# A change to a kernel

A Trainium2 kernel in raw Bass. Each change is traced through the code before it is run; then its result is given, and at the end why.

## The inputs

From the reference program:

~~~python
D_MODEL = 1024
BATCH = 1
SEQ = 512
DEPTH = 2
DEC_BATCH = 8
DEC_SEQ = 1
PAST_LEN = 2048
PAGE_SIZE = 128
N_HEADS = 8
N_KV_HEADS = 2
KV_GROUP = N_HEADS // N_KV_HEADS
ATTN_WIDTH = D_MODEL // 2
HEAD_DIM = ATTN_WIDTH // N_HEADS
ROPE_THETA = 500000.0
N_IDX_HEADS = 8
IDX_DIM = 64
TOPK_MAX = 256
Q_BLOCK = 128
POOL_WINDOWS = (2, 4, 8, 16)
N_POOL_GROUPS = len(POOL_WINDOWS)
POOL_WIDTH = D_MODEL - ATTN_WIDTH
POOL_GROUP_DIM = POOL_WIDTH // N_POOL_GROUPS
POOL_BUF = max(POOL_WINDOWS) - 1
D_FF = 2816
CONV_WIDTH = 3
RMS_EPS = 1e-6
SPLIT_SIZES = (ATTN_WIDTH, N_KV_HEADS * HEAD_DIM, N_KV_HEADS * HEAD_DIM,
               N_IDX_HEADS * IDX_DIM, IDX_DIM, N_IDX_HEADS, POOL_WIDTH)
IN_WIDTH = sum(SPLIT_SIZES)
kernel_name = "hymba_dsa_pool_convffn_step"
_drawn_inputs = setup_inputs
def setup_inputs(seed: int = 0) -> dict:
    key = jax.random.key(seed)
    ks = jax.random.split(key, 24)
    n_pages = PAST_LEN // PAGE_SIZE
    n_phys = (DEC_BATCH * n_pages * 5) // 4
    f32 = jnp.float32
    nrm = lambda k, shape, s=1.0: jax.random.normal(k, shape, f32) * s
    gain = lambda k: 1.0 + 0.05 * jax.random.normal(k, (DEPTH, D_MODEL), f32)
    page_table = jax.random.permutation(ks[7], n_phys)[:DEC_BATCH * n_pages].reshape(DEC_BATCH, n_pages).astype(jnp.int32)
    return {
        'x_prompt': nrm(ks[0], (BATCH, SEQ, D_MODEL)),
        'x_sample': nrm(ks[1], (DEC_BATCH, DEC_SEQ, D_MODEL)),
        'cache_k': nrm(ks[2], (DEPTH, n_phys, PAGE_SIZE, N_KV_HEADS, HEAD_DIM)),
        'cache_v': nrm(ks[3], (DEPTH, n_phys, PAGE_SIZE, N_KV_HEADS, HEAD_DIM)),
        'cache_idx_k': nrm(ks[4], (DEPTH, n_phys, PAGE_SIZE, IDX_DIM)),
        'state_pool': nrm(ks[5], (DEPTH, DEC_BATCH, POOL_BUF, POOL_WIDTH)),
        'state_conv': nrm(ks[6], (DEPTH, DEC_BATCH, CONV_WIDTH - 1, D_FF)),
        'page_table': page_table,
        'g_pre_mix': gain(ks[8]),
        'w_in': nrm(ks[9], (DEPTH, D_MODEL, IN_WIDTH), D_MODEL ** -0.5),
        'w_pool': nrm(ks[10], (DEPTH, N_POOL_GROUPS, POOL_GROUP_DIM, POOL_GROUP_DIM), POOL_GROUP_DIM ** -0.5),
        'pool_scale': 1.0 + 0.1 * nrm(ks[11], (DEPTH, POOL_WIDTH)),
        'w_out': nrm(ks[12], (DEPTH, D_MODEL, D_MODEL), D_MODEL ** -0.5),
        'g_post_mix': gain(ks[13]),
        'g_pre_ffn': gain(ks[14]),
        'w_gate': nrm(ks[15], (DEPTH, D_MODEL, D_FF), D_MODEL ** -0.5),
        'w_val': nrm(ks[16], (DEPTH, D_MODEL, D_FF), D_MODEL ** -0.5),
        'conv_w': nrm(ks[17], (DEPTH, CONV_WIDTH, D_FF), 0.5),
        'conv_b': nrm(ks[18], (DEPTH, D_FF), 0.02),
        'w_down': nrm(ks[19], (DEPTH, D_FF, D_MODEL), D_FF ** -0.5),
        'g_post_ffn': gain(ks[20]),
    }
def setup_inputs(seed=0):
    import zlib
    import numpy as np
    out = dict(_drawn_inputs(seed))
    spreads = {}
    factors = {'conv_b': 2.801}
    for name, (base, spread) in spreads.items():
        noise = np.random.default_rng([zlib.crc32(name.encode()), seed]).standard_normal(out[name].shape)
        drawn = base * np.exp(spread * noise) if base else spread * noise
        out[name] = __import__('jax').numpy.asarray(drawn.astype(out[name].dtype))
    for name, factor in factors.items():
        out[name] = (out[name] * factor).astype(out[name].dtype)
    return out
~~~

## The kernel

This version passes the check below. Parts that the changes do not touch are left out, as marked.

~~~python
from contextlib import ExitStack
import numpy as np
import concourse.bass as bass
from concourse import mybir
F32 = mybir.dt.float32
BF16 = mybir.dt.bfloat16
F32R = mybir.dt.float32r
I32 = mybir.dt.int32
ALU = mybir.AluOpType
ACT = mybir.ActivationFunctionType
AX = mybir.AxisListType
P = 128
D_MODEL, SEQ, DEPTH, NB = 1024, 512, 2, 8
PAST, PAGE = 2048, 128
N_PHYS = 160
N_HEADS, HD = 8, 64
TOPK_P, TOPK_S = 128, 256
WINDOWS = (2, 4, 8, 16)
POOL_BUF = 15
# ... lines 20 to 24 left out
NF = D_FF // P
TOK = SEQ + NB
HT = TOK // 2
# ... lines 28 to 30 left out
KVW = 328
NEG = -3.0e38
TAKEN = -3.3e38
KEYS_BEFORE = {1: 0, 2: 256, 3: 640}
# ... lines 35 to 45 left out
def constants():
    c = np.zeros((P, NCONST), np.float32)
    def put(name, a, rows=P):
        lo, hi = CO[name]
# ... lines 50 to 68 left out
    for t in range(5):
        rows = P if t < 4 else NB
# ... lines 71 to 96 left out
    lo, hi = CO["bits"]
    c.view(np.int32)[:, lo:hi] = 0
    for r in range(PAIRS):
        for i in range(3):
            c.view(np.int32)[:, lo + 3 * r + i] = (i + 1) << 2 * (PAIRS - 1 - r)
    c.view(np.int32)[:, lo + 3 * PAIRS] = 1 << 2 * PAIRS
# ... lines 103 to 110 left out
C_DN = C_GV + NF
CHUNKS = C_DN + KD
def dmas_before(c):
    return c // 2 + 1
# ... lines 115 to 124 stand in the diff
def build(nc, A, O, scratch, pages):
    ctx = ExitStack()
    class Signal:
        def __init__(self, name, per, first=0):
            self.sem, self.per, self.first = ctx.enter_context(nc.semaphore(name)), per, first
        def __call__(self, rnd, n):
            return self.sem, rnd * self.per + (n + self.first)
# ... lines 132 to 141 left out
    with ctx:
        place = {}
        def sb(name, shape, dt=F32):
            place[name] = -(-nc.sbuf_base // 32) * 32
            return ctx.enter_context(nc.sbuf_tensor(name, shape, dt))
# ... lines 147 to 149 left out
        def const(name, rows=P):
            lo, hi = CO[name]
            return C[0:rows, lo:hi]
        ident, ones = const("ident"), const("ones")
# ... lines 154 to 157 left out
        yR = sb("yR", [P, NF * TOK])
# ... lines 159 to 163 left out
        NAT = sb("NAT", [P, 5, KVW])
        kid = sb("kid", [P, 5, 2, HD])
        kT = sb("kT", [P, TOK])
        kiT = sb("kiT", [P, TOK])
        WI = sb("WI", [P, 5, 8])
        QQ = sb("QQ", [P, 8 * TOK])
        qiT = QQ[:, 0:4 * TOK].rearrange("p (k t) -> p k t", k=4)
        qT = QQ[:, 4 * TOK:].rearrange("p (k t) -> p k t", k=4)
# ... lines 172 to 174 left out
        SQ = sb("SQ", [P, 4, TOK])
# ... lines 176 to 180 left out
        sc2 = SQ[:, 1, 0:P]
        pT2 = SQ[:, 1, P:2 * P].rearrange("p (t c) -> p t c", t=2)
# ... lines 183 to 211 left out
        YH = [tile_of(n, a) for n, tiles in (("NAT", range(3)), ("kid", range(1)), ("kT", range(1)), ("kiT", range(1)),
                                             ("SEL", range(6)), ("hT", range(8)), ("SQ", range(2, 4))) for a in tiles]
        S, S2, J, J2 = (yR[:, 6144 + 129 * i:6273 + 129 * i] for i in range(4))
        SA, PA = (yR[0:64, 6660 + 257 * i:6917 + 257 * i] for i in range(2))
        posI = yR[:, 7686:8070].bitcast(I32).rearrange("p (a c) -> p a c", a=3)
        IK = yR[:, 0:64 * P].rearrange("p (b j r) -> p b j r", b=NB, j=NPP)
        KVG = yR[:, 0:16 * 256].rearrange("p (j d) -> p j d", j=16)
        KTS = yR[:, 4096:6144].rearrange("p (j d) -> p j d", j=16)
        DIFF = yR[:, 8192:8192 + 4 * TOK].rearrange("p (g t) -> p g t", g=4)
        cosR, sinR = (yR[:, a:a + TOK] for a in (10272, 10272 + TOK))
        OA = yR[:, 0:1024].bitcast(BF16).rearrange("p (c i) -> p c i", i=16)
        OB = yR[:, 1024:3072].bitcast(BF16).rearrange("p (c w i) -> p c w i", w=2, i=16)
# ... lines 224 to 226 left out
        RS = moR[:, 0:1024]
        qM = yR[:, 8192:8192 + 9 * P]
        qMs = qM.rearrange("p (b s) -> p b s", b=NB)[:, :, 0:16]
        spread = yR[:, 9344:9344 + P + 2 * (NPP - 1)]
# ... lines 231 to 236 stand in the diff
        part_of = sb("part_of", [P, PAGE_PARTS], I32)
        phys = sb("phys", [P, NB, NPG])
        base = sb("base", [P, 1])
        qb = sb("qb", [P, NB, 8])
# ... lines 241 to 248 left out
        unread = [yR[:, 3072 + 129 * i:3201 + 129 * i] for i in range(3)]
# ... lines 250 to 255 left out
        pn = sb("pn", [8, 64])
        ps = ctx.enter_context(nc.psum_tensor("ps", [P, 8, 512], F32))
# ... lines 258 to 308 left out
        rope_done = Signal("rope_done", 8)
        dot_mm = Signal("dot_mm", 24)
        dot_relu = Signal("dot_relu", 24)
        dot_acc = Signal("dot_acc", 24)
# ... lines 313 to 335 left out
        kg_in = Signal("kg_in", 16 * 16)
        tables = Signal("tables", 0)
        sums_ready = Signal("sums_ready", 9)
        edge_done = Signal("edge_done", 12)
# ... lines 340 to 348 stand in the diff
        pv_mm = Signal("pv_mm", UNITS)
# ... lines 350 to 357 stand in the diff
        sp_mm = Signal("sp_mm", 1)
        sp_ev = Signal("sp_ev", 2)
        so_mm = Signal("so_mm", 1)
# ... lines 361 to 369 left out
        dve_step = Steps("dve_step", DVE_STEPS)
        passed = {e.engine: Signal(f"passed{i}", 0) for i, e in
                  enumerate((nc.sync, nc.gpsimd, nc.tensor, nc.scalar, nc.vector))}
# ... lines 373 to 384 left out
        def wait_alone(eng, sem, value):
            eng.wait_ge(sem, value)
            eng.sem_inc(passed[eng.engine].sem, 1)
# ... lines 388 to 390 left out
        def _(sp):
# ... lines 392 to 406 left out
            def layer(l):
# ... lines 408 to 465 left out
                sp.dma_start(O["pool_rows"][l], XPb[:, :, SEQ:SEQ + POOL_BUF]).then_inc(out_sync.sem, 16)
# ... lines 467 to 509 left out
        def _(gp):
            kv_rows = A["kv_rows"].rearrange("l n c -> (l n) c")
            def cos_part(l, j):
                wait_alone(gp, *evac(l, Q_T - 4 + j + 1))
                wait_alone(gp, *rope_done(l, max(j - 1, 4)))
                nc.gpsimd.tensor_tensor(QC[:, j % 2, :], QZ[:, j % 2, :], cosR, ALU.mult
                                        ).then_inc(qc_ready.sem, 1)
            def pooled(l, g):
                w = WINDOWS[g]
                res = (LA[:, 0], LB[:, 0], LA[:, 2], LB[:, 2])[g]
                edge = const("edge")[:, POOL_BUF * g:POOL_BUF * (g + 1)]
                nc.gpsimd.tensor_tensor(res[:, 15:30], res[:, 15:30], edge, ALU.mult).then_inc(edge_done.sem, 1)
                wait_alone(gp, *edge_done(l, 3 * g + 1))
                nc.gpsimd.tensor_scalar(res[:, 15:527], res[:, 15:527], 1.0 / w, None, ALU.mult
                                        ).then_inc(edge_done.sem, 1)
                nc.gpsimd.tensor_scalar(DIFF[:, g, SEQ:TOK], XS[:, g, :], 1.0 / w - 1.0, None, ALU.mult
                                        ).then_inc(edge_done.sem, 1)
                wait_alone(gp, *edge_done(l, 3 * g + 3))
                nc.gpsimd.tensor_tensor(DIFF[:, g, 0:SEQ], res[:, 15:527], XPb[:, g, 15:527], ALU.subtract
                                        ).then_inc(diff_ready.sem, 1)
                nc.gpsimd.tensor_tensor(DIFF[:, g, SEQ:TOK], DIFF[:, g, SEQ:TOK], prevs_all[:, l, 8 * g:8 * g + 8],
                                        ALU.add).then_inc(diff_ready.sem, 1)
            def add_updates(l, at):
                for k in range(KD):
                    wait_alone(gp, *upd(l, at + k + 1))
# ... lines 535 to 537 left out
            def layer(l):
                if l == 0:
                    gp.wait_ge(page_ids.sem, 16)
                else:
                    wait_alone(gp, *x_ready(l, KD))
# ... lines 543 to 546 left out
                for q in range(PAGE_PARTS):
                    wait_alone(gp, *part_rows(l, q + 1))
                    if q >= 2:
                        wait_alone(gp, *pages_out[q - 2](l, 16))
# ... lines 551 to 553 left out
                if l:
                    wait_alone(gp, *tile_done(l, 0))
                nc.gpsimd.memset(qM, 0.0).then_inc(qm_zero.sem, 1)
                wait_alone(gp, *rstd_ready(l, 1))
                for j in range(4):
                    wait_alone(gp, *evac(l, XP_T + j + 1))
                    nc.gpsimd.tensor_tensor(XPb[:, j, POOL_BUF:], XPb[:, j, POOL_BUF:], rstd[:, 0:SEQ], ALU.mult
                                            ).then_inc(sums_ready.sem, 1)
                nc.gpsimd.tensor_tensor(XS[:, :, :], XS[:, :, :],
                                        rstd[:, SEQ:TOK].unsqueeze(1).broadcast_to([P, 4, NB]), ALU.mult
                                        ).then_inc(sums_ready.sem, 1)
                wait_alone(gp, *sums_ready(l, 5))
                wait_alone(gp, *sT_mm(l, 1))
                for q in range(2, PAGE_PARTS):
                    wait_alone(gp, *pages_out[q](l, 16))
                nc.gpsimd.tensor_tensor(LA[:, :, 1:527], XPb[:, :, 1:527], XPb[:, :, 0:526], ALU.add
                                        ).then_inc(sums_ready.sem, 1)
                wait_alone(gp, *sums_ready(l, 6))
                nc.gpsimd.tensor_tensor(LB[:, :, 3:527], LA[:, 1:4, 3:527], LA[:, 1:4, 1:525], ALU.add
                                        ).then_inc(sums_ready.sem, 1)
                wait_alone(gp, *sums_ready(l, 7))
                nc.gpsimd.tensor_tensor(LA[:, 2:4, 7:527], LB[:, 1:3, 7:527], LB[:, 1:3, 3:523], ALU.add
                                        ).then_inc(sums_ready.sem, 1)
                wait_alone(gp, *sums_ready(l, 8))
                nc.gpsimd.tensor_tensor(LB[:, 2, 15:527], LA[:, 3, 15:527], LA[:, 3, 7:519], ALU.add
                                        ).then_inc(sums_ready.sem, 1)
                for j in range(4, 8):
                    cos_part(l, j)
# ... lines 582 to 589 stand in the diff
                wait_alone(gp, *list_out(l, 16))
                gp.dma_start(IDX[:, :, :], scratch.rearrange("b (p t) -> p b t", t=2)).then_inc(list_in.sem, 16)
                wait_alone(gp, *list_in(l, 16))
                for j in range(2 * NB):
                    nc.gpsimd.indirect_dma_start(
                        KVG[:, j, :], None, kv_rows,
                        bass.IndirectOffsetOnAxis(ap=IDX[:, j // 2, j % 2:j % 2 + 1], axis=0)).then_inc(kg_in.sem, 16)
                add_updates(l, 0)
                def conv_kept(i, u):
                    wait_alone(gp, *gate_ev(l, i + 1))
                    out = CVO[:, i:i + 1, :] if isinstance(i, int) else CVO[:, bass.ds(i, 1), :]
                    nc.gpsimd.tensor_copy(out, G[:, u:u + 1, 512:522]).then_inc(co_ev.sem, 1)
                with gp.Fori(0, NF // 2) as r:
# ... lines 603 to 608 left out
        def _(pe):
            pe.sem_inc(tile_done.sem, 1)
            mm, turn = nc.tensor.matmul, nc.tensor.transpose
            pe.wait_ge(norm_in.sem, 32)
            def state_sums():
                pe.wait_ge(const_in.sem, 32)
                pe.wait_ge(prev_in.sem, 32)
                rows = NB * POOL_BUF
# ... lines 617 to 627 left out
            def along_tokens(l, n):
                pe.wait_ge(*col_ready(l, n + 1))
                for t in range(5):
                    a, b = t * P, min(t * P + P, TOK)
                    for f in range(2):
                        lo, hi = max(a, f * HT), min(b, (f + 1) * HT)
# ... lines 634 to 658 left out
            def layer(l):
# ... lines 660 to 692 left out
                for j in range(4):
# ... lines 694 to 697 left out
                    if j == 1:
# ... lines 699 to 709 left out
                        turn(ps[:, 7, 8:8 + NB], NAT[0:NB, 4, 0:P], ident[0:NB, 0:NB]).then_inc(kt_mm.sem, 1)
# ... lines 711 to 714 left out
                pe.wait_ge(*rope_done(l, 4))
                mm(ps[:, 6, 0:32], const("swap"), qiT[:, 0:4, SEQ:TOK], start=True, stop=True
                   ).then_inc(qib_mm.sem, 1)
                mm(ps[:, 7, 0:8], const("ofrow", 8), WI[0:8, 4, :], start=True, stop=True).then_inc(qib_mm.sem, 1)
# ... lines 719 to 744 left out
                def count(s):
                    def go():
                        wait_alone(pe, *cnt_ready(l, s + 1))
                        if s in (23 - SCORED, 24 - SCORED):
                            pe.wait_ge(*dot_relu(l, 24))
                        n = 1 if s < 2 else 3
                        mm(ps[:, count_bank(s), 300:300 + n], const("same"), tallies[s % 2][:, 0:n],
                           start=True, stop=True).then_inc(cnt_mm.sem, 1)
                    return go
                def pick_a():
                    wait_alone(pe, *pick_ready(l, 2))
                    mm(ps[:, 4, 304:305], const("same"), cntA, start=True, stop=True).then_inc(pick_mm.sem, 1)
                    mm(ps[:, 4, 305:306], const("below"), cntB, start=True, stop=True).then_inc(pick_mm.sem, 1)
                def pick_b():
                    wait_alone(pe, *pick_ready(l, 3))
                    mm(ps[:, 4, 306:307], const("below"), cntA, start=True, stop=True).then_inc(pick_mm.sem, 1)
                    mm(ps[0:64, 4, 307:308], const("newto"), J[:, 128:129], start=True, stop=True
                       ).then_inc(pick_mm.sem, 1)
                def pick_c():
                    wait_alone(pe, *pick_ready(l, 4))
                    turn(ps[:, 5, 0:P], S2[:, 0:P], ident).then_inc(pos_mm.sem, 1)
                counts = [count(s) for s in range(COUNTS)] + [pick_a, pick_b, pick_c]
                for d in range(24):
                    t, h = 1 + d // 8, d % 8
                    if d == 0:
                        pe.wait_ge(*rope_done(l, 4))
# ... lines 771 to 775 left out
                    rows = slice(64 * (h % 2), 64 * (h % 2) + 64)
                    mm(ps[:, 4 + d % 2, 0:P * (t + 1)], qiT[rows, h // 2, t * P:(t + 1) * P],
                       kiT[rows, 0:P * (t + 1)], start=True, stop=True).then_inc(dot_mm.sem, 1)
# ... lines 779 to 801 left out
                def pool_tiles():
# ... lines 803 to 815 left out
                def pick_d():
                    wait_alone(pe, *hot_ready(l, 1))
                    for b in range(NB):
                        for j in range(NPG):
                            c = NPG * b + j
                            last = mm(ps[0:16, 3, 256 + 32 * b:288 + 32 * b], OA[:, c, :],
# ... lines 822 to 824 left out
                def keys_turned(q):
# ... lines 826 to 828 left out
                    for i in range(4):
                        last = turn(ps[:, 3, i * P:(i + 1) * P], KVG[:, 4 * q + i, 0:P], ident)
                    last.then_inc(ks_mm.sem, 1)
                def sample_scores():
# ... lines 833 to 846 stand in the diff
                def sample_probs_turned():
                    wait_alone(pe, *sp_ready(l, 2))
# ... lines 849 to 866 stand in the diff
                    rows = slice(64 * (h // 4), 64 * (h // 4) + 64)
                    if t == 0:
                        pe.wait_ge(*rope_done(l, 5 + h % 4))
                    if i == 0:
# ... lines 871 to 878 stand in the diff
                    if i == 1:
                        wait_alone(pe, *pos_used(l, 1))
                    elif i >= 2:
                        pe.wait_ge(*pt_ev(l, i - 1))
                    for kt in range(t + 1):
                        last = turn(ps[:, 4 + i % 2, kt * P:(kt + 1) * P], ARP[i % 4][:, kt * P:(kt + 1) * P], ident)
                    last.then_inc(pt_mm.sem, 1)
                def values(i):
                    t = i // N_HEADS
                    n, j = divmod(HEADS[i % N_HEADS], 4)
                    pe.wait_ge(*pt_ev(l, i + 1))
                    if i % N_HEADS == 0 and t >= 2:
                        pe.wait_ge(*pms_ev(l, 1))
                        pe.wait_ge(*o_ev(l, t - 1))
                    for kt in range(t + 1):
                        last = mm(ps[64 * n:64 * n + 64, 6 + t % 2, j * P:(j + 1) * P],
                                  NAT[:, kt, 200 + 64 * n:264 + 64 * n], ART[:, i % 2, kt * P:(kt + 1) * P],
                                  start=(kt == 0), stop=(kt == t))
                    last.then_inc(pv_mm.sem, 1)
                for i in range(UNITS + 3):
                    if i < UNITS:
# ... lines 900 to 906 left out
                pe.wait_ge(*neg_max(l, UNITS))
# ... lines 908 to 962 left out
                                     lambda k: YH[k], lambda k: tile_of("yR", k), NF, there)
# ... lines 964 to 968 left out
        def _(act):
            for signal in (evac, so_ev):
                act.sem_inc(signal.sem, 1)
            def copy(out, in_):
                return nc.scalar.activation(out, in_, ACT.Copy)
# ... lines 974 to 976 left out
            def rstd_copied(l, n):
                act.wait_ge(*row_mm(l, n + 1))
                copy(halves(rstd[:, :]), ps[:, 4:6, 0:HT]).then_inc(rstd_ready.sem, 1)
# ... lines 980 to 983 left out
            def h_and_squares(l, n, gain_of, h, signal):
                for k in range(KD):
# ... lines 986 to 989 left out
                    nc.scalar.activation(h(k), xT[:, k, :], ACT.Copy, scale=gain_of(k)).then_inc(signal.sem, 1)
                    square_free(l, n, k)
                    nc.scalar.activation(squares_at(n, k), xT[:, k, :], ACT.Square).then_inc(sq_ready.sem, 1)
            def upper(out, in_, signal):
                copy(out, in_).then_inc(signal.sem, 1)
# ... lines 995 to 999 left out
            def layer(l):
# ... lines 1001 to 1017 left out
                def q_copy(j, g):
# ... lines 1019 to 1022 left out
                    copy(halves(QZ[:, j % 2, :]), main(g)).then_inc(evac.sem, 1)
# ... lines 1024 to 1030 left out
                copy(kiT[:, 0:SEQ], ps[:, 4, :]).then_inc(kt_ev.sem, 1)
                act.wait_ge(*kt_mm(l, 2))
                copy(kT[:, 0:SEQ], ps[:, 5, :]).then_inc(kt_ev.sem, 1)
                act.wait_ge(*kt_mm(l, 3))
                copy(kiT[:, SEQ:TOK], ps[:, 7, 0:NB]).then_inc(kt_ev.sem, 1)
                copy(kT[:, SEQ:TOK], ps[:, 7, 8:8 + NB]).then_inc(kt_ev.sem, 1)
                q_copy(2, QI_T + 2)
                q_copy(3, QI_T + 3)
                def xp_copy(j):
# ... lines 1040 to 1043 left out
                    copy(XS[:, j, :], X[:, 1, SEQ - HT:HT]).then_inc(evac.sem, 1)
# ... lines 1045 to 1047 left out
                lo, hi = slice(0, 64), slice(64, 128)
# ... lines 1049 to 1051 left out
                copy(low[:, 0], qiT[lo, :, SEQ:TOK]).then_inc(qib_ev.sem, 1)
                copy(low[:, 1], swapped[lo]).then_inc(qib_ev.sem, 1)
                copy(high[:, 1], qiT[hi, :, SEQ:TOK]).then_inc(qib_ev.sem, 1)
                copy(high[:, 0], swapped[hi]).then_inc(qib_ev.sem, 1)
                xp_copy(0)
                for d in range(24):
                    n = P * (2 + d // 8)
                    act.wait_ge(*dot_mm(l, d + 1))
                    if d >= 4:
                        act.wait_ge(*dot_acc(l, d - 3))
# ... lines 1062 to 1069 left out
                    elif d == SCORED:
                        act.wait_ge(*sT_mm(l, 2))
                        copy(S[:, 0:P], ps[:, 7, 0:P]).then_inc(sT_ev.sem, 1)
                for j in range(4):
                    q_copy(4 + j, Q_T + j)
                def pool_out():
                    for g in range(4):
                        act.wait_ge(*tile_done(l, PM_T + g + 1))
                        nc.scalar.activation(hT[:, 4 + g, 0:SEQ], ps[:, 3 + 3 * (g % 2), :], ACT.Copy,
                                             scale=vecs[:, l, 32 + g:33 + g]).then_inc(evac.sem, 1)
                    act.wait_ge(*pms_mm(l, 1))
                    for g in range(4):
# ... lines 1082 to 1089 stand in the diff
                    n = P * (1 + i // N_HEADS)
                    act.wait_ge(*neg_max(l, i + 1))
                    if i >= 4:
                        act.wait_ge(*pt_mm(l, i - 3))
# ... lines 1094 to 1099 stand in the diff
                    if i >= 2:
                        act.wait_ge(*pv_mm(l, i - 1))
                    copy(ART[:, i % 2, 0:n], ps[:, 4 + i % 2, 0:n]).then_inc(pt_ev.sem, 1)
                def upper_out(c):
# ... lines 1104 to 1107 left out
                    upper(MH[k], hT[:, k, :], mhi_ready)
                for i in range(UNITS + 3):
                    if 22 <= i < 26:
                        q = i - 22
# ... lines 1112 to 1127 stand in the diff
                    if i < UNITS:
# ... lines 1129 to 1134 stand in the diff
                        t = (i - 3) // N_HEADS
# ... lines 1136 to 1145 stand in the diff
                        if i == 16:
                            act.wait_ge(*evac(l, WO_T))
                            act.wait_ge(*pms_ev(l, 1))
                        upper_mixed(i // 2 - 8)
                    elif i == 25:
                        upper_out(0)
                act.wait_ge(*out_sync(l, 16 * 10))
                act.wait_ge(*so_mm(l, 1))
                for n in range(2):
                    r = slice(64 * n, 64 * n + 64)
                    o = ps[r, 3, 256:320].rearrange("p (b h) -> p h b", b=NB)
                    copy(hT[r, 0:4, SEQ:TOK], o[:, 4 * n:4 * n + 4, :]).then_inc(so_ev.sem, 1)
                def upper_weights(i, r, u, a, first=False):
# ... lines 1159 to 1162 left out
                    if not first:
# ... lines 1164 to 1229 left out
        def _(dve):
            tt, ts, stt = nc.vector.tensor_tensor, nc.vector.tensor_scalar, nc.vector.scalar_tensor_tensor
# ... lines 1232 to 1236 left out
            def sum_squares(l, n, ready, before=None):
                for k in range(1, KD):
# ... lines 1239 to 1243 left out
                    tt(SUM[:, :], (SUM if k >= 2 else SQ[:, 0])[:, :], squares_at(n, k), ALU.add).then_inc(sq_used.sem, 1)
            def inverse_root(l, n):
# ... lines 1246 to 1250 left out
                nc.vector.reciprocal(rcol[:, :], rcol[:, :]).then_inc(col_ready.sem, 1)
            def update(l, n, a, ready, before=None, after=None):
                sum_squares(l, n, ready, before)
                inverse_root(l, n)
                dve.wait_ge(*row_mm(l, n + 1))
                for k in range(KD):
                    stt(halves(mo[:, k, :]), halves(mo[:, k, :]), gain(l, a, k), ps[:, 4:6, 0:HT], ALU.mult, ALU.mult
                        ).then_inc(upd.sem, 1)
                    if after:
                        after(k)
            def layer(l):
                st = dve_step
                st.begin(l)
                def then_wait(ins):
                    st.add(ins)
                    wait_alone(dve, *st.last())
# ... lines 1267 to 1305 left out
                def best(t, r):
                    lo, n = KEYS_BEFORE[t], P * (t + 1)
# ... lines 1308 to 1310 left out
                def taken(t, r):
                    lo, n = KEYS_BEFORE[t], P * (t + 1)
# ... lines 1313 to 1315 left out
                def chosen(t):
                    lo, n = KEYS_BEFORE[t], P * (t + 1)
# ... lines 1318 to 1328 left out
                def add_dots(d):
# ... lines 1330 to 1333 left out
                    if h:
                        dve.wait_ge(*dot_acc(l, d))
                    stt(sc, RB[:, d % 4, 0:n], WI[:, t, h:h + 1],
                        sc if h else const("mask")[:, 384 - P * t:384 - P * t + n],
                        ALU.mult, ALU.add).then_inc(dot_acc.sem, 1)
# ... lines 1339 to 1341 left out
                then_wait(tt(wcol[:, 0:8], ps[:, 7, 0:8], const("head"), ALU.mult))
# ... lines 1343 to 1345 left out
                ts(spread, const("spread"), wcol[:, 8:9], None, ALU.mult).then_inc(w_spread.sem, 2)
# ... lines 1347 to 1371 left out
                def bits_start():
                    dve.wait_ge(*sT_ev(l, 1))
                    dve.wait_ge(*sT_mm(l, 2))
                    then_wait(tt(S[:, 128:129], ps[:, 7, 128:129], const("newneg"), ALU.add))
                    count(0)
                def bits_sign():
                    dve.wait_ge(*cnt_mm(l, 1))
                    then_wait(ts(cols[:, 8:9], counted(0), float(TOPK_S), -2.0, ALU.is_lt, ALU.mult))
                    st.add(ts(sgn, cols[:, 8:9], 1.0, None, ALU.add))
                    then_wait(ts(kth, cols[:, 8:9], -(PAST + 1 - 2 * TOPK_S + 1) / 2.0, float(TOPK_S),
# ... lines 1382 to 1386 left out
                    then_wait(nc.vector.tensor_copy(cand(1), bits[:, 3 * PAIRS:3 * PAIRS + 1]))
                    count(1)
                def bit_pair(s):
# ... lines 1390 to 1392 left out
                    if n == 1:
                        then_wait(ts(fell, counted(s), kth, float(1 << b), ALU.is_lt, ALU.mult))
                    else:
                        then_wait(ts(passed_by, counted(s), kth, None, ALU.is_lt, ALU.add, accum_out=fails))
                        then_wait(ts(fell, fails, float(1 << b), None, ALU.mult))
                    top = cand(s, n - 1)
                    if s + 1 < COUNTS:
                        then_wait(stt(cands[(s + 1) % 2], bits[:, 3 * s - 3:3 * s], fell, top.broadcast_to([P, 3]),
                                      ALU.bitwise_or, ALU.bitwise_xor))
                        count(s + 1)
                    else:
                        then_wait(tt(cand(s + 1), fell, top, ALU.bitwise_xor))
                        then_wait(tt(thr, cand(s + 1).bitcast(F32), sgn, ALU.mult))
                        pick_a()
                def pick_a():
                    ts(J[:, :], S[:, :], thr, None, ALU.is_gt, ALU.add, accum_out=cntA).then_inc(pick_ready.sem, 1)
                    ts(J2[:, :], S[:, :], thr, None, ALU.is_equal, ALU.add, accum_out=cntB
                       ).then_inc(pick_ready.sem, 1)
                def pick_b():
# ... lines 1412 to 1414 left out
                    then_wait(nc.vector.tensor_copy(offs, ps[:, 4, 305:306]))
                    then_wait(nc.vector.tensor_tensor_scan(S2[:, :], J2[:, :], J2[:, :], offs, ALU.add, ALU.bypass))
                    then_wait(stt(S2[:, :], S2[:, :], need, J2[:, :], ALU.is_le, ALU.mult))
                    then_wait(tt(J[:, :], J[:, :], S2[:, :], ALU.add))
                    ts(J2[:, 0:128], J[:, 0:128], 1.0, None, ALU.mult, ALU.add, accum_out=cntA
                       ).then_inc(pick_ready.sem, 1)
                def pick_c():
                    dve.wait_ge(*pick_mm(l, 4))
                    st.add(nc.vector.tensor_copy(snegc, ps[0:64, 4, 307:308]))
                    then_wait(nc.vector.tensor_copy(offs, ps[:, 4, 306:307]))
                    then_wait(nc.vector.tensor_tensor_scan(S2[:, 0:128], J[:, 0:128], J[:, 0:128], offs,
# ... lines 1426 to 1431 left out
                def rank(n):
                    for _ in range(n):
                        act_on, *at = ranks.pop(0)
                        act_on(*at)
                for d in range(8, SCORED + 1):
                    add_dots(d)
                for n, step in enumerate(steps):
                    step()
                    d = SCORED + 1 + n
                    if d < 24:
# ... lines 1442 to 1451 stand in the diff
                    return ap.unsqueeze(2).broadcast_to([P, P, 16])
                def slots():
                    dve.wait_ge(*pos_mm(l, 1))
                    ts(posI[:, 0, :], ps[:, 5, 0:P], -1.0, None, ALU.add).then_inc(pos_used.sem, 1)
                    wait_alone(dve, *pos_used(l, 1))
                    st.add(ts(posI[:, 1, :], posI[:, 0, :], 4, None, ALU.arith_shift_right))
                    then_wait(ts(posI[:, 2, :], posI[:, 0, :], 15, None, ALU.bitwise_and))
                def hot_high():
                    st.add(tt(OA[:, :, :], wide(posI[:, 1, :]), iota, ALU.is_equal))
                def hot_low():
                    then_wait(tt(OB[:, :, 1, :], wide(posI[:, 2, :]), iota, ALU.is_equal))
                def hot_rows():
                    then_wait(tt(OB[:, :, 0, :], OB[:, :, 1, :], wide(phys[:, :, :].rearrange("p b j -> p (b j)")),
                                 ALU.mult))
                    ts(OB[:, :, 1, :], OB[:, :, 1, :], const("tok"), None, ALU.mult).then_inc(hot_ready.sem, 1)
                def pick_e():
                    dve.wait_ge(*list_ev(l, 1))
# ... lines 1469 to 1476 stand in the diff
                    st.add(tt(SA[:, 256:257], SA[:, 256:257], cols[0:64, 9:10], ALU.add))
                    then_wait(stt(SA[:, 255:256], snegc, NEG, SA[:, 255:256], ALU.mult, ALU.add))
                    nc.vector.tensor_reduce(sm[:, 0:1], SA[:, :], AX.X, ALU.max, negate=True).then_inc(ss_ready.sem, 1)
                def sample_probs():
                    dve.wait_ge(*se_ready(l, 1))
                    then_wait(nc.vector.reciprocal(sm[:, 2:3], sm[:, 1:2]))
# ... lines 1483 to 1489 stand in the diff
                    dve.wait_ge(*qk_mm(l, i + 1))
                    if i >= 2:
                        dve.wait_ge(*exp_done(l, i - 1))
                    out = const("mask")[:, 384:512] if t == 0 else NOT[:, KEYS_BEFORE[t]:KEYS_BEFORE[t] + n]
                    nc.vector.tensor_tensor_reduce(ARS[:, i % 2, 0:n], ps[:, i % 3, 0:n], out, -1.0, -TAKEN,
                                                   ALU.add, ALU.min, att[:, i % 4, 0:1]).then_inc(neg_max.sem, 1)
# ... lines 1496 to 1504 stand in the diff
                       ).then_inc(olo_ready.sem, 1)
                def lower_mixed(tiles):
                    for k in tiles:
# ... lines 1508 to 1510 left out
                for i in range(UNITS + 1):
                    if 4 <= i < 2 * N_HEADS:
                        rank(-(-len(ranks) // (2 * N_HEADS - i)))
                    if i < UNITS:
                        if i and i % N_HEADS == 0:
                            dve.wait_ge(*sel_ready(l, i // N_HEADS))
                        masked(i)
                    if i in picks:
                        picks[i]()
# ... lines 1520 to 1540 left out
                def lower_y(tiles):
                    for k in tiles:
                        dve.wait_ge(*yhi_ready(l, k + 1))
                        tt(tile_of("yR", k), yT[:, k, :], YH[k], ALU.subtract).then_inc(ylo_ready.sem, 1)
# ... lines 1545 to 1564 left out
                then_wait(ms)
# ... lines 1566 to 1628 left out
def laid_out(x):
# ... lines 1630 to 1636 left out
    rows = np.concatenate([a["x_prompt"][0], a["x_sample"][:, 0]])
# ... lines 1638 to 1649 left out
    att = wo[:, :512].reshape(DEPTH, 2, 4, HD, D_MODEL).transpose(0, 2, 1, 3, 4).reshape(DEPTH, 512, D_MODEL)
# ... lines 1651 to 1659 left out
def returned(r):
    rows = r["yT"].transpose(1, 0, 2).reshape(D_MODEL, TOK).T
    pool_p = r["pool_rows"].transpose(0, 3, 2, 1).reshape(DEPTH, 1, POOL_BUF, 512)
    last = r["pool_last"].transpose(0, 3, 2, 1).reshape(DEPTH, NB, 1, 512)
# ... lines 1664 to 1682 left out
~~~

## The check

Each version is built for the chip and then run in the instruction-level simulator with its race detector on. The run must end, and the outputs must be finite and agree with the reference within bounds. A version can fail by a data race, a semaphore race, a deadlock, NaN or inf, wrong values, a read of memory that it has not written, or a refusal by the build. The simulator fills memory that was never written with NaN and refuses most reads of bytes that still belong to an earlier tile.

## Change 1, to the kernel above

~~~diff
--- before.py
+++ after.py
@@ -115,10 +115,11 @@
 SLOT_DMAS = (dmas_before(CHUNKS - 2), dmas_before(CHUNKS - 1))
 UNITS = NT * N_HEADS
 COUNTS = 2 + PAIRS
+PADDED = 12
 SCORED = 10
 ROPES = {16: (4,), 18: (5,), 19: (6,)}
 HEADS = (0, 4, 1, 5, 2, 6, 3, 7)
-DVE_STEPS = 211
+DVE_STEPS = 195
 SPLITS = 2 * NF + 2 * KD
 PAGE_PARTS = 4
 PART_DIMS = HD // PAGE_PARTS
@@ -231,6 +232,8 @@
         ARS = QQ[:, 0:1024].rearrange("p (a t) -> p a t", a=2)
         ART = QQ[:, 1024:2048].rearrange("p (a t) -> p a t", a=2)
         ARP = [moR[:, a:a + SEQ] for a in (527, 1581, 2635)] + [SQ[:, 2, 0:SEQ]]
+        kPad = yR[:, 10272:10272 + 2 * TOK].rearrange("p (n t) -> p n t", n=2)
+        qbz = SQ[:, 3, 0:NB * 64].rearrange("p (b c) -> p b c", b=NB)
         att = sb("att", [P, 4, 4])
         PT = sb("PT", [P, NB, NPG], I32)
         page_of = sb("page_of", [P, 1], I32)
@@ -340,9 +343,13 @@
         diff_ready = Signal("diff_ready", 8)
         pms_mm = Signal("pms_mm", 1)
         pms_ev = Signal("pms_ev", 1)
+        pad_zero = Signal("pad_zero", 1)
+        pad_ev = Signal("pad_ev", 2)
+        qbz_zero = Signal("qbz_zero", 1)
         qk_mm = Signal("qk_mm", UNITS)
         neg_max = Signal("neg_max", UNITS)
         exp_done = Signal("exp_done", UNITS)
+        recip = Signal("recip", 2 * N_HEADS)
         prob_ready = Signal("prob_ready", UNITS)
         pt_mm = Signal("pt_mm", UNITS)
         pt_ev = Signal("pt_ev", UNITS)
@@ -350,8 +357,8 @@
         o_ev = Signal("o_ev", NT)
         ks_mm = Signal("ks_mm", 4)
         ks_ev = Signal("ks_ev", 4)
-        qs_mm = Signal("qs_mm", 3)
-        qs_ev = Signal("qs_ev", 2)
+        qs_mm = Signal("qs_mm", 2)
+        qs_ev = Signal("qs_ev", 1)
         ss_ready = Signal("ss_ready", 1)
         se_ready = Signal("se_ready", 1)
         sp_ready = Signal("sp_ready", 2)
@@ -582,8 +589,13 @@
                 if l == 0:
                     wait_alone(gp, const_in.sem, 32)
                     wait_alone(gp, prev_ev.sem, 1)
+                wait_alone(gp, *dot_acc(l, 24))
+                nc.gpsimd.memset(qbz, 0.0).then_inc(qbz_zero.sem, 1)
                 wait_alone(gp, *sums_ready(l, 9))
-                for g in range(4):
+                pooled(l, 0)
+                wait_alone(gp, *rope_done(l, 8))
+                nc.gpsimd.memset(kPad, 0.0).then_inc(pad_zero.sem, 1)
+                for g in range(1, 4):
                     pooled(l, g)
                 wait_alone(gp, *list_ready(l, 1))
                 gp.dma_start(scratch.rearrange("b (h i) -> h b i", h=16), ixi[:, :, :]).then_inc(list_out.sem, 16)
@@ -833,14 +845,8 @@
                     wait_alone(pe, *ks_ev(l, 4))
                     wait_alone(pe, *qib_ev(l, 6))
                     for b in range(NB):
-                        for t in range(2):
-                            last = mm(ps[:, 3, 64 * t + 8 * b:64 * t + 8 * b + 8], KTS[:, 2 * b + t, :], qb[:, b, :],
-                                      start=True, stop=True)
-                    last.then_inc(qs_mm.sem, 1)
-                def scores_by_row():
-                    wait_alone(pe, *qs_ev(l, 1))
-                    for t in range(2):
-                        last = turn(ps[0:64, 3, P * (t + 1):P * (t + 2)], sc2[:, 64 * t:64 * t + 64], ident)
+                        last = mm(ps[0:64, 3, 0:2 * P], qbz[:, b, :], KTS[:, 2 * b:2 * b + 2, :].rearrange("p t k -> p (t k)"),
+                                  start=(b == 0), stop=(b == NB - 1))
                     last.then_inc(qs_mm.sem, 1)
                     mm(ps[0:64, 3, 400:408], qb[:, :, :].rearrange("p b h -> p (b h)"), kT[:, SEQ:TOK],
                        start=True, stop=True).then_inc(qs_mm.sem, 1)
@@ -849,18 +855,22 @@
                     for t in range(2):
                         turn(ps[:, 3, 64 * t:64 * t + 64], PA[:, P * t:P * (t + 1)], ident[0:64, 0:64])
                     turn(ps[0:8, 3, P:P + 64], pnd[:, :], ident[0:64, 0:64]).then_inc(sp_mm.sem, 1)
-                def sample_values():
-                    wait_alone(pe, *sp_ev(l, 2))
-                    mm(ps[:, 3, 256:320], NAT[0:NB, 4, 200:328], pn[:, :], start=True, stop=False,
-                       skip_group_check=True)
-                    for b in range(NB):
-                        for t in range(2):
-                            last = mm(ps[:, 3, 256 + 8 * b:264 + 8 * b], KVG[:, 2 * b + t, P:2 * P],
-                                      pT2[:, t, 8 * b:8 * b + 8], start=False,
-                                      stop=(b == NB - 1 and t == 1), skip_group_check=True)
-                    last.then_inc(so_mm.sem, 1)
-                picks = {6: pick_d, 14: pool_tiles, 26: sample_scores, 28: scores_by_row, 33: sample_probs_turned,
-                         34: sample_values}
+                def sample_values(first, n):
+                    def go():
+                        if first == 0:
+                            wait_alone(pe, *sp_ev(l, 2))
+                            mm(ps[:, 3, 256:320], NAT[0:NB, 4, 200:328], pn[:, :], start=True, stop=False,
+                               skip_group_check=True)
+                        for b in range(first, first + n):
+                            for t in range(2):
+                                last = mm(ps[:, 3, 256 + 8 * b:264 + 8 * b], KVG[:, 2 * b + t, P:2 * P],
+                                          pT2[:, t, 8 * b:8 * b + 8], start=False,
+                                          stop=(b == NB - 1 and t == 1), skip_group_check=True)
+                        if first + n == NB:
+                            last.then_inc(so_mm.sem, 1)
+                    return go
+                picks = {5: pick_d, 14: pool_tiles, 26: sample_scores, 30: sample_probs_turned}
+                picks.update({31 + j: sample_values(2 * j, 2) for j in range(4)})
                 picks.update({21 + q: (lambda q=q: keys_turned(q)) for q in range(4)})
                 def scores(i):
                     t, h = i // N_HEADS, HEADS[i % N_HEADS]
@@ -871,8 +881,13 @@
                         pe.wait_ge(*evac(l, PM_T))
                     if i >= 3:
                         pe.wait_ge(*neg_max(l, i - 2))
-                    mm(ps[:, i % 3, 0:P * (t + 1)], qT[rows, h % 4, t * P:(t + 1) * P],
-                       kT[rows, 0:P * (t + 1)], start=True, stop=True).then_inc(qk_mm.sem, 1)
+                    if i == PADDED:
+                        pe.wait_ge(*pad_ev(l, 2))
+                    if i < PADDED:
+                        q, keys = qT[rows, h % 4, t * P:(t + 1) * P], kT[rows, 0:P * (t + 1)]
+                    else:
+                        q, keys = qT[:, h % 4, t * P:(t + 1) * P], kPad[:, h // 4, 0:P * (t + 1)]
+                    mm(ps[:, i % 3, 0:P * (t + 1)], q, keys, start=True, stop=True).then_inc(qk_mm.sem, 1)
                 def turn_probs(i):
                     t = i // N_HEADS
                     pe.wait_ge(*prob_ready(l, i + 1))
@@ -1082,8 +1097,17 @@
                         last = nc.scalar.activation(hT[:, 4 + g, SEQ:TOK], ps[:, 3, NB * g:NB * (g + 1)], ACT.Copy,
                                                     scale=vecs[:, l, 32 + g:33 + g])
                     last.then_inc(pms_ev.sem, 1)
+                def keys_padded():
+                    act.wait_ge(*pad_zero(l, 1))
+                    for n in range(2):
+                        r = slice(64 * n, 64 * n + 64)
+                        copy(kPad[r, n, 0:SEQ], kT[r, 0:SEQ]).then_inc(pad_ev.sem, 1)
                 def sample_queries():
                     act.wait_ge(*rope_done(l, 8))
+                    act.wait_ge(*qbz_zero(l, 1))
+                    for n, r in enumerate((lo, hi)):
+                        for b in range(NB):
+                            copy(qbz[r, b, 8 * b + 4 * n:8 * b + 4 * n + 4], qT[r, :, SEQ + b])
                     copy(qb[lo, :, 0:4].rearrange("p b j -> p j b"), qT[lo, :, SEQ:TOK]).then_inc(qib_ev.sem, 1)
                     copy(qb[hi, :, 4:8].rearrange("p b j -> p j b"), qT[hi, :, SEQ:TOK]).then_inc(qib_ev.sem, 1)
                 def exponentials(i):
@@ -1094,6 +1118,11 @@
                     a = att[:, i % 4, :]
                     nc.scalar.activation(ARP[i % 4][:, 0:n], ARS[:, i % 2, 0:n], ACT.Exp, bias=a[:, 0:1], scale=-1.0,
                                          accum_out=a[:, 1:2]).then_inc(exp_done.sem, 1)
+                def scaled(i):
+                    n = P * (1 + i // N_HEADS)
+                    act.wait_ge(*recip(l, i + 1))
+                    nc.scalar.activation(ARP[i % 4][:, 0:n], ARP[i % 4][:, 0:n], ACT.Copy, scale=att[:, i % 4, 2:3]
+                                         ).then_inc(prob_ready.sem, 1)
                 def probs_copied(i):
                     n = P * (1 + i // N_HEADS)
                     act.wait_ge(*pt_mm(l, i + 1))
@@ -1112,16 +1141,13 @@
                         act.wait_ge(*ks_mm(l, q + 1))
                         copy(KTS[:, 4 * q:4 * q + 4, :].rearrange("p j d -> p (j d)"), ps[:, 3, :]).then_inc(ks_ev.sem, 1)
                     elif i == 27:
-                        act.wait_ge(*qs_mm(l, 1))
-                        copy(sc2[:, :], ps[:, 3, 0:P]).then_inc(qs_ev.sem, 1)
-                    elif i == 29:
-                        act.wait_ge(*qs_mm(l, 3))
-                        copy(SA[:, 0:256], ps[0:64, 3, P:3 * P]).then_inc(qs_ev.sem, 1)
-                    elif i == 31:
+                        act.wait_ge(*qs_mm(l, 2))
+                        copy(SA[:, 0:256], ps[0:64, 3, 0:2 * P]).then_inc(qs_ev.sem, 1)
+                    elif i == 28:
                         act.wait_ge(*ss_ready(l, 1))
                         nc.scalar.activation(PA[:, :], SA[:, :], ACT.Exp, bias=sm[:, 0:1], accum_out=sm[:, 1:2]
                                              ).then_inc(se_ready.sem, 1)
-                    elif i == 34:
+                    elif i == 31:
                         act.wait_ge(*sp_mm(l, 1))
                         copy(pT2[:, :, :].rearrange("p t c -> p (t c)"), ps[:, 3, 0:P]).then_inc(sp_ev.sem, 1)
                         copy(pn[:, :], ps[0:8, 3, P:P + 64]).then_inc(sp_ev.sem, 1)
@@ -1129,6 +1155,8 @@
                         exponentials(i)
                     if i == 14:
                         pool_out()
+                    if 1 <= i <= 2 * N_HEADS:
+                        scaled(i - 1)
                     if 2 <= i < UNITS + 2:
                         probs_copied(i - 2)
                     if i >= 3 and (i - 3) % N_HEADS == N_HEADS - 1:
@@ -1136,10 +1164,13 @@
                         act.wait_ge(*pv_mm(l, i - 2))
                         copy(hT[:, 0:4, t * P:(t + 1) * P], ps[:, 6 + t % 2, :].rearrange("p (j q) -> p j q", j=4)
                              ).then_inc(o_ev.sem, 1)
-                    if i == 8:
+                    if i == 6:
                         act.wait_ge(*list_mm(l, 1))
                         copy(ix[:, :, :, :], ps[0:16, 3, 256:512].rearrange("p (b w i) -> p w b i", w=2, i=16)
                              ).then_inc(list_ev.sem, 1)
+                    elif i == 8:
+                        act.wait_ge(*rope_done(l, 8))
+                        keys_padded()
                     elif i == 10:
                         sample_queries()
                     elif i in (16, 18, 20, 22):
@@ -1442,10 +1473,10 @@
                         add_dots(d)
                         rank(1 if d >= 16 else 0)
                     else:
-                        rank(2)
+                        rank(3 if n == 19 else 2)
                     for j in ROPES.get(n, ()):
                         rope(j)
-                rank(4)
+                rank(7)
                 rope(7)
                 iota = const("iota16").unsqueeze(1).broadcast_to([P, P, 16])
                 def wide(ap):
@@ -1469,8 +1500,8 @@
                     then_wait(stt(ixf[:, :, :], ix[:, 0], float(PAGE), ix[:, 1], ALU.mult, ALU.add))
                     ts(ixi[:, :, :], ixf[:, :, :], base[0:16, :], None, ALU.add).then_inc(list_ready.sem, 1)
                 def sample_max():
-                    dve.wait_ge(*qs_mm(l, 3))
-                    dve.wait_ge(*qs_ev(l, 2))
+                    dve.wait_ge(*qs_mm(l, 2))
+                    dve.wait_ge(*qs_ev(l, 1))
                     then_wait(tt(tmp8[:, :], ps[0:64, 3, 400:408], const("diag", 64), ALU.mult))
                     then_wait(nc.vector.tensor_reduce(SA[:, 256:257], tmp8[:, :], AX.X, ALU.add))
                     then_wait(ts(cols[0:64, 9:10], snegc, -NEG, NEG, ALU.mult, ALU.add))
@@ -1483,7 +1514,7 @@
                     ts(PA[:, :], PA[:, :], sm[:, 2:3], None, ALU.mult).then_inc(sp_ready.sem, 1)
                     dve.wait_ge(*sp_ready(l, 1))
                     ts(pnd[:, :], const("diag", 64), PA[:, 256:257], None, ALU.mult).then_inc(sp_ready.sem, 1)
-                picks = {0: slots, 1: hot_high, 2: hot_low, 3: hot_rows, 9: pick_e, 30: sample_max, 32: sample_probs}
+                picks = {0: slots, 1: hot_high, 2: hot_low, 3: hot_rows, 7: pick_e, 27: sample_max, 29: sample_probs}
                 def masked(i):
                     t = i // N_HEADS
                     n = P * (t + 1)
@@ -1496,9 +1527,13 @@
                 def normalised(i):
                     n = P * (1 + i // N_HEADS)
                     dve.wait_ge(*exp_done(l, i + 1))
-                    then_wait(nc.vector.reciprocal(att[:, i % 4, 2:3], att[:, i % 4, 1:2]))
-                    ts(ARP[i % 4][:, 0:n], ARP[i % 4][:, 0:n], att[:, i % 4, 2:3], None, ALU.mult
-                       ).then_inc(prob_ready.sem, 1)
+                    inverse = nc.vector.reciprocal(att[:, i % 4, 2:3], att[:, i % 4, 1:2])
+                    if i < 2 * N_HEADS:
+                        inverse.then_inc(recip.sem, 1)
+                    else:
+                        then_wait(inverse)
+                        ts(ARP[i % 4][:, 0:n], ARP[i % 4][:, 0:n], att[:, i % 4, 2:3], None, ALU.mult
+                           ).then_inc(prob_ready.sem, 1)
                 def lower_out(c):
                     dve.wait_ge(*ohi_ready(l, c + 1))
                     tt(lower_w(c % 2, 0, 2048), wslot(c)[:, 0:2048], OH[c % 2], ALU.subtract
~~~

### Trace

1. Hunks in order.
- `PADDED = 12`, `DVE_STEPS` 211→195.
- New views: `kPad` = yR columns 10272..11311; `qbz` = SQ slot 3, columns 0..511.
- New signals: `pad_zero` (1), `pad_ev` (2), `qbz_zero` (1), `recip` (16). `qs_mm` goes 3→2 and `qs_ev` 2→1.
- GpSimd: memsets of `qbz` and `kPad` around `pooled(0)`.
- PE: sample scores become one 8-step accumulation in bank 3, and `scores_by_row` goes. `sample_values` is split over trips 31..34, `pick_d` moves 6→5, and scores from unit 12 use `kPad`.
- ACT: `keys_padded`, `qbz` copies, `scaled`, moved trips.
- DVE: rank counts, `pick_e` 9→7, `sample_max` 30→27, `sample_probs` 32→29. `normalised` is split at unit 16.

2. Step count. `normalised` loses one `then_wait` for each of units 0..15, which is 16 steps, and 211-16 = 195. `sample_max` keeps its steps. The extra `rank` calls pop the same list earlier; the later `rank(-(-len(ranks) // (2 * N_HEADS - i)))` takes the remainder, so the total stays put.

3. Does `kPad` land on live tables? `cosR` is 10272..10791 and `sinR` 10792..11311, exactly the two `kPad` planes; yR has 22*520 = 11440 columns, so it fits. The memset waits `rope_done(l, 8)`, the last rope, which follows its `cos_part`. ACT waits `pad_zero(l, 1)`, writes rows 64n..64n+63 of plane n, and PE waits `pad_ev(l, 2)` at unit 12. The bytes are written before they are read. Are ACT's own earlier `kT` writes complete? ACT has passed `neg_max(l, 9)`, which follows scores that read `kT`.

4. Are the padded scores right? For h = 5, `qT[:, 1, ...]` holds heads 1 and 5 in its halves; `kPad[:, 1]` is zero in rows 0..63 and holds kT below. Only head 5 contributes. Columns stop at 512, within the copied range. Every rope needed has been awaited by trip 7: `HEADS[6]` = 3 gives `rope_done(l, 8)`.

5. `qbz`: the memset waits `dot_acc(l, 24)`, and ACT waits `qbz_zero`. Copies go to row half n, plane b, columns 8b+4n..8b+4n+3, with shape [64,4] on both sides. Trip b=0 fills columns 0..7, b=4 fills 32..39, b=7 fills 56..63; the others remain zero. PE waits `qib_ev(l, 6)`, carried by later copies on ACT's strict FIFO. `ARP[3]` is SQ slot 2, so it does not overlap. Whether an unprinted alias reaches SQ slot 3 cannot be seen.

6. Sample scores: output `ps[0:64, 3, 0:256]`, stationary [128,64], moving [128,256]. This is within one bank. b=0 starts, b=7 stops, and row 8b+h gets only its own sample's keys plus zeros. The own-token product at 400:408 starts afterwards, clearing bits but not data. Two increments match `qs_mm(l, 2)`. ACT copies SA at 27, and DVE waits for it (`qs_ev(l, 1)`) before reading bank 3. The removed `qs_ev` wait protected only `sc2`, which has gone.

7. Moved trips as a deadlock question. ACT 27 needs PE 26; DVE 27 needs ACT's copy at the top of 27; ACT 28 needs `ss_ready` from DVE 27; DVE 29 needs ACT 28; PE 30 needs DVE 29; ACT 31 needs PE 30; PE 31 needs ACT 31's first block. Each producer stands ahead of anything that needs the consumer. `pick_d` at PE 5 needs `hot_ready` from DVE 3, ACT 6 needs PE 5, DVE 7 needs ACT 6. No cycle appears.

8. `sample_values`: b = 0,1 / 2,3 / 4,5 / 6,7 at trips 31..34; one start, and `so_mm` only at 34. Printed work between uses other banks, so the open group in bank 3 survives.

9. `scaled` data. ACT at trip i waits `recip(l, i)` and rescales `ARP[(i-1) % 4]`. The reciprocal waited `exp_done`, so the in-place read follows the exponential's completion. `att[..., 2:3]` is reused four units later, after exp(i+4) has waited `pt_mm(l, i+1)`. That closes reuse.

10. Who raises `prob_ready`? Units 0..15: ACT, `).then_inc(prob_ready.sem, 1)` in `scaled`. Units 16..31: DVE, in `normalised`. PE waits `prob_ready(l, i + 1)`, a plain count. For unit 15 in layer 0 that is value 16. Can DVE's unit 16 supply the sixteenth increment before `scaled(15)` does?

11. ACT trip 16 issues `exponentials(16)` first, then `scaled(15)`. DVE's `normalised(16)` waits only `exp_done(l, 17)`, which is exp(16) finishing, not `scaled(15)`. `scaled(15)` waits `recip(l, 16)`, already given. So after exp(16) the two engines run freely: ACT rescaling unit 15, DVE taking the reciprocal and scaling unit 16.

12. Does another line order them? `masked(17)` waits `qk_mm(l, 18)` and `exp_done(l, 16)`; scores(17) waits `neg_max(l, 15)`. Neither passes through `scaled(15)`. PE would order it if turn_probs(15) preceded scores(17). The call lines are left out, as are DVE's trip lines, where a `mhi_ready` wait might stand before `normalised`. The printed pipeline (`probs_copied(i - 2)`, values three behind, four ARP buffers with `pt_mm(l, i - 3)`) points to turning two trips behind, after scores(17). Then 15 ACT increments plus DVE's one reach 16, and PE may turn unit 15 unscaled. ACT's shorter work makes the bad order unlikely in time, but no printed line excludes it.

13. Later values: 17 and up need all ACT increments, so the seam at unit 15/16 is the sole ambiguity.

14. Weighing: address, shape, count and deadlock checks close where printed. The open fault is `prob_ready` raised by two unordered engines around unit 16, a wait that different increments can meet. It depends on left-out call order, yet the printed waits do not close it. The forecast is a semaphore race at the switch from ACT to DVE scaling.

Verdict before the run: it fails with a semaphore race (chance of passing: 33 in 100).

### Result

The version failed with a semaphore race.

~~~text
SemaphoreRace: DVE (I-9477) increments semaphore 193:prob_ready from 16 to 17 and is not ordered after PE (I-1797)'s wait for it >= 16, which can be met by Activation (I-7426) (incremented it to 16) and also by this update: on hardware the wait may pass after either.
~~~

## Trying a fix

Steps 10 and 11 found it. Activation's increment of `prob_ready` to 16 is `scaled(15)`; DVE's, from 16 to 17, is unit 16 in `normalised`; PE's wait for 16 is `turn_probs(15)`. DVE's increment can be given an order after Activation's sixteenth, at this change of raiser.

~~~diff
--- before.py
+++ after.py
@@ -1533,4 +1533,6 @@
                     else:
                         then_wait(inverse)
+                        if i == 2 * N_HEADS:
+                            dve.wait_ge(*prob_ready(l, i))
                         ts(ARP[i % 4][:, 0:n], ARP[i % 4][:, 0:n], att[:, i % 4, 2:3], None, ALU.mult
                            ).then_inc(prob_ready.sem, 1)
~~~

DVE now raises unit 16's `prob_ready` only after Activation's sixteenth increment in that layer, so PE's wait for 16 cannot be met by it. `scaled(15)` stands behind `exponentials(16)` and needs only reciprocals already issued, so no cycle forms. The wait adds no counted DVE step. The main risk is a second fault that the first hid, such as an unprinted alias of `qbz` or of `kPad`. Chance of passing: 82 in 100.

The patched version passed the check.

The run confirms that `dve.wait_ge(*prob_ready(l, i))` at unit 16 closes the reported race with no deadlock; the patched version was not run on a chip. It cures the fault: DVE's first increment in a layer follows all sixteen of ACT's. It gives up DVE's scaling of unit 16 beside ACT's `scaled(15)`, and keeps the rest of the change. The aliases that the forecast feared raised nothing. Unit 16 is the only change of raiser within a layer, not in the whole run: the raiser also changes back, from DVE at unit 31 of layer 0 to ACT at unit 0 of layer 1, and the check reported nothing there.

## Why change 1 failed

For a wait for at least a count, an increment that it did not count is safe when ordered after the wait, or after the increments that the wait counted; this is a settled rule of the check. DVE's increment had neither order. In the original kernel DVE alone raised `prob_ready`, in unit order, which gave the second.

On a chip the bad order would let PE transpose unit 15 while unscaled. By the Trainium skill's ScalarE and VectorE pages, ACT's 256-column pass probably finishes before DVE's reciprocal plus 384 columns; whether a chip meets the bad order is not run.

The trace in hindsight. Steps 10 and 11 decided it. Step 12 leaned on left-out call order and trip lines; the message settles that nothing there orders DVE's increment after PE's wait. The pass of the patched version shows that an order after ACT's increments is enough.

Step 6 is false where it says the removed wait "protected only `sc2`": `qs_ev(l, 1)` also held PE's `turn` into `ps[0:64, 3, P * (t + 1):P * (t + 2)]` until ACT's read of `ps[:, 3, 0:P]`, the same bank, had finished. In the new code PE's next printed write to bank 3 waits for `sp_ready(l, 2)`, after ACT's and DVE's reads, so no fault follows.

Step 13 holds: DVE's unit 17 needs `exponentials(17)`, which ACT issues after `scaled(15)`.

To carry over. When part of a loop's work moves to another engine but keeps its counting semaphore, check the first units after the switch: the first increments of the engine that takes over must be ordered after the waits of earlier units that do not count them but that they could help to meet, or after the increments that those waits count; otherwise one cure is to give each engine its own semaphore.
